# A change to a kernel

A Trainium2 kernel in raw Bass. Each change is traced through the code before it is run; then its result is given, and at the end why.

## The inputs

From the reference program:

~~~python
D_MODEL = 1024
BATCH = 1
SEQ = 512
DEPTH = 1
ATTN_HEADS = 8
ATTN_KV_HEADS = 2
ATTN_GROUP = ATTN_HEADS // ATTN_KV_HEADS
ATTN_HEAD_DIM = 64
ATTN_WIDTH = ATTN_HEADS * ATTN_HEAD_DIM
KV_WIDTH = ATTN_KV_HEADS * ATTN_HEAD_DIM
WINDOW = 128
ATTN_BLOCK = 128
HGRN_HEADS = 4
HGRN_DK = 128
HGRN_DV = 128
HGRN_WIDTH = HGRN_HEADS * HGRN_DK
HGRN_V_WIDTH = HGRN_HEADS * HGRN_DV
HGRN_CHUNK = 32
N_BRANCHES = 2
IN_WIDTH = ATTN_WIDTH + 2 * KV_WIDTH + 2 * HGRN_WIDTH + 2 * HGRN_V_WIDTH + N_BRANCHES * D_MODEL
PEER_HEADS = 8
PEER_N_KEYS = 128
PEER_N_EXPERTS = PEER_N_KEYS * PEER_N_KEYS
PEER_KEY_DIM = 128
PEER_TOPK = 16
PEER_TOKEN_BLOCK = 128
EPS = 1e-6
MASK_VALUE = -1e30
NSA_HEADS = 8
NSA_KV_GROUPS = 2
NSA_HPG = NSA_HEADS // NSA_KV_GROUPS
NSA_HEAD_DIM = 64
NSA_WIDTH = NSA_HEADS * NSA_HEAD_DIM
NSA_KV_WIDTH = NSA_KV_GROUPS * NSA_HEAD_DIM
CMP_BLOCK = 32
CMP_STRIDE = 16
CMP_HIDDEN = 128
SLC_BLOCK = 64
SLC_TOPK = 16
WINDOW_2 = 512
N_BRANCH = 3
MLA_HEADS = 8
def setup_inputs(seed=0):
    out = dict(first_inputs(seed))
    for name, value in second_inputs(seed + 1).items():
        if name != "x":
            out[name + "_2"] = value
    return out
def setup_inputs(seed=0):
    import zlib
    import numpy as np
    out = dict(_drawn_inputs(seed))
    spreads = {}
    factors = {'hgrn_lb_logits': 4.482,
     'hgrn_norm_g': 3.29,
     'norm_final_g': 2.875,
     'ada_b_2': 8.0,
     'norm_g_2': 8.0,
     'cmp_pos_2': 8.0,
     'cmp_k_w1_2': 6.258,
     'cmp_k_w2_2': 5.691,
     'q_norm_g_2': 8.0,
     'w_q_up_2': 2.933,
     'kv_norm_g_2': 8.0,
     'final_norm_g_2': 2.843}
    for name, (base, spread) in spreads.items():
        noise = np.random.default_rng([zlib.crc32(name.encode()), seed]).standard_normal(out[name].shape)
        drawn = base * np.exp(spread * noise) if base else spread * noise
        out[name] = __import__('jax').numpy.asarray(drawn.astype(out[name].dtype))
    for name, factor in factors.items():
        out[name] = (out[name] * factor).astype(out[name].dtype)
    return out
~~~

## The kernel

This version passes the check below. Parts that the changes do not touch are left out, as marked.

~~~python
from contextlib import ExitStack
import numpy as np
import concourse.bass as bass
from concourse import mybir
F32 = mybir.dt.float32
F32R = mybir.dt.float32r
BF16 = mybir.dt.bfloat16
I32 = mybir.dt.int32
U32 = mybir.dt.uint32
ALU = mybir.AluOpType
ACT = mybir.ActivationFunctionType
AX = mybir.AxisListType
P = 128
T = 512
NT = T // P
D = 1024
KD = D // P
HEADS = 8
# ... lines 19 to 21 left out
EXP_N = 128
TOPK = 16
# ... lines 24 to 53 left out
def program(nc, io):
    top = ExitStack()
    def sb(stack, name, shape, dt=F32):
        return stack.enter_context(nc.sbuf_tensor(name, shape, dt))
# ... lines 58 to 60 left out
        used.update(s.num for s in out)
# ... lines 62 to 72 left out
    ps = top.enter_context(nc.psum_tensor("ps", [P, 8, 512], F32))
# ... lines 74 to 81 left out
    def cst(name):
        a, w = CST[name]
        return cf[:, a:a + w]
# ... lines 85 to 98 left out
    class Turner:
        def __init__(self):
            self.loaded = [top.enter_context(nc.semaphore(f"tn_loaded{k}")) for k in range(3)]
            self.stored = [top.enter_context(nc.semaphore(f"tn_stored{k}")) for k in range(3)]
            self.turned = top.enter_context(nc.semaphore("tn_turned"))
# ... lines 104 to 109 left out
        def load(self, sp):
            j, n = self.n_load, len(self.src) * self.unit
            if j - self.first >= n:
                sp.wait_ge(self.turned, j - n + self.unit)
# ... lines 114 to 119 left out
        def after(self, sp):
            j = self.n_store
            k = (j - self.first) // self.unit % len(self.dst)
            sp.wait_ge(self.turned, j + self.unit)
            rows = u_rows[j * EXP_N:(j + self.unit) * EXP_N]
            for q in range(4):
                sp.dma_start(rows[:, q * 256:(q + 1) * 256].rearrange("(b l) d -> l b d", l=32),
                             self.dst[k][32 * q:32 * q + 32].rearrange("l j b k d -> l (j b) (k d)")).then_inc(self.stored[k], 16)
# ... lines 128 to 135 left out
        def turn(self, v):
# ... lines 137 to 144 left out
            nc.vector.transpose(self.dst[b][:, x], self.src[a][:, x].rearrange("p k (b l) -> p b k l", b=4)).then_inc(self.turned, 1)
# ... lines 146 to 157 left out
    class Weights:
# ... lines 159 to 167 left out
        def make_hi(self, act, i):
            act.wait_ge(self.loaded[i % RING], 16 * (i // RING + 1))
            nc.scalar.activation(self.hi[:, i % 2], self.raw[:, i % RING], ACT.Copy).then_inc(self.hi_ready, 1)
        def make_lo(self, pool, i):
            pool.wait_ge(self.hi_ready, i + 1)
            nc.gpsimd.tensor_tensor(self.lo[:, i % 2], self.raw[:, i % RING], self.hi[:, i % 2].bitcast(F32),
                                    ALU.subtract).then_inc(self.lo_ready, 1)
    def norm_stage(name, src, kt, mean, gain, shift=None, dst_hi=None, dst_lo=None, dst=None, ahead=None, store=None, keep=None):
        with ExitStack() as st:
# ... lines 177 to 186 left out
            if ahead is not None or store is not None:
                @block.sync
                def _(sp):
# ... lines 190 to 193 left out
                    if store is not None:
                        for k in range(kt):
                            sp.wait_ge(y_ready, k + 1)
                            sp.dma_start(store[:, k], dst[:, k]).then_inc(stored, 16)
                        sp.wait_ge(stored, 16 * kt)
            @block.scalar
            def _(act):
# ... lines 201 to 208 left out
                nc.scalar.activation(rstd[:], ps[:, 0], ACT.Sqrt, bias=cst("eps")).then_inc(root_ready, 1)
                if dst is None:
                    for k in range(kt):
                        act.wait_ge(y_ready, k + 1)
                        nc.scalar.activation(both(dst_hi[:, k]), normed(k), ACT.Copy).then_inc(hi_ready, 1)
# ... lines 214 to 219 left out
            def _(v):
                step = Chain(v, dve)
                def make_lo(k):
                    nc.vector.tensor_tensor(both(dst_lo[:, k]), normed(k), both(dst_hi[:, k]).bitcast(F32), ALU.subtract).then_inc(lo_dve, 1)
# ... lines 224 to 243 left out
            if dst is None:
                @block.gpsimd
                def _(pool):
# ... lines 247 to 249 left out
                    for k in range(0, kt, 2):
                        pool.wait_ge(hi_ready, k + 1)
                        nc.gpsimd.tensor_tensor(both(dst_lo[:, k]), normed(k), both(dst_hi[:, k]).bitcast(F32),
                                                ALU.subtract).then_inc(lo_pool, 1)
# ... lines 254 to 350 left out
    def attention_stage(name, jobs, units, chunks=NT, turns=0):
# ... lines 352 to 354 left out
        with ExitStack() as st:
# ... lines 356 to 360 left out
            scores_ready, negmax_ready, exp_ready, prob_ready, turned, copied, pv_done, unit_out, dve, sinkexp = sems(
# ... lines 362 to 374 left out
            def _(pe):
                def pv(g):
# ... lines 377 to 380 left out
                    pe.wait_ge(copied, last_job[g] + 1)
# ... lines 382 to 386 left out
                for i in range(n + 4):
# ... lines 388 to 399 left out
                    if i >= 3 and i - 3 < n:
# ... lines 401 to 403 left out
                        if j >= NPT:
                            pe.wait_ge(copied, j - NPT + 1)
# ... lines 406 to 408 left out
                        mm.then_inc(turned, 1)
# ... lines 410 to 450 left out
            def _(act):
                def copy(j):
                    job = jobs[j]
                    g = job["group"]
                    act.wait_ge(turned, j + 1)
# ... lines 456 to 459 left out
                    nc.scalar.activation(ptT[:, g % 2, c0:c0 + chunks, q * P:(q + 1) * P],
                                         ps[:, 3 + j % NPT, 0:chunks * P].rearrange("p (c q) -> p c q", c=chunks),
                                         ACT.Copy).then_inc(copied, 1)
                for j in range(n + 2):
                    if j < n:
                        job = jobs[j]
                        act.wait_ge(negmax_ready, j + 1)
                        if j >= NPB:
                            act.wait_ge(turned, j - NPB + 1)
# ... lines 469 to 505 left out
        for i, (name, dst) in enumerate(panels):
# ... lines 507 to 535 left out
    def running_sum(_, chain):
        src, dst = bA, bB
        for s in (1, 2, 4, 8, 16):
# ... lines 539 to 542 left out
            src, dst = dst, src
# ... lines 544 to 567 left out
    turned, last_turn = with_turns([("v", vt[:])] + [(f"hv {i}", hv[:, i]) for i in range(4)], hg[:, 2:4])
# ... lines 569 to 647 left out
    with ExitStack() as st:
        tok = sb(st, "kdec_tok", [P, HG, NT, P])
        NST = 8
# ... lines 651 to 653 left out
        S = dict(zip(names, sems(st, " ".join("hg_" + x for x in names))))
# ... lines 655 to 661 left out
        def _(act):
            for t in range(NT):
                act.wait_ge(S["turned"], t + 1)
                nc.scalar.activation(tok[:, :, t], ps[:, t % 2].rearrange("p (h d) -> p h d", h=HG), ACT.Copy).then_inc(S["tokc"], 1)
            for t in range(NT):
                act.wait_ge(S["o"], t + 1)
                nc.scalar.activation(hf[:, :, t * P:(t + 1) * P], ps[:, 6 + t % 2].rearrange("p (h s) -> p h s", h=HG),
                                     ACT.Copy).then_inc(S["oe"], 1)
        @block.vector
        def _(v):
# ... lines 672 to 674 left out
            for c in range(NC_):
                if c % 4 == 0:
# ... lines 677 to 680 left out
                    for h in range(HG):
                        ins = nc.vector.copy_predicated(at[:, t % 2, h], cst("hgrn_mask").bitcast(I32),
                                                        ps[:, 2 + t % 2, h * P:(h + 1) * P])
                    ins.then_inc(S["am"], 1)
                if c < NC_ - 1:
# ... lines 686 to 688 left out
                    if (c + 1) % 4 == 0 and c + 1 >= NST:
                        v.wait_ge(S["o"], (c + 1 - NST) // 4 + 1)
                    for h in range(HG):
# ... lines 692 to 694 left out
                        else:
                            ins = nc.vector.scalar_tensor_tensor(
                                out=state[:, (c + 1) % NST, h], in0=state[:, c % NST, h],
                                scalar=eb[:, h, c * CHUNK + CHUNK - 1:(c + 1) * CHUNK], in1=d, op0=ALU.mult, op1=ALU.add)
# ... lines 699 to 701 left out
        def _(pe):
            for t in range(NT):
# ... lines 704 to 707 left out
                mm.then_inc(S["turned"], 1)
# ... lines 709 to 723 left out
            def out(t):
# ... lines 725 to 728 left out
                for h in range(HG):
                    bank = ps[:, 6 + t % 2, h * P:(h + 1) * P]
                    nc.tensor.matmul(bank, hv[:, h, t], at[:, t % 2, h], start=True, stop=False, skip_group_check=True)
                    for c in range(4 * t, 4 * t + 4):
                        if c:
                            s = slice(CHUNK * (c % 4), CHUNK * (c % 4) + CHUNK)
                            mm = nc.tensor.matmul(bank[:, s], state[:, c % NST, h], hq[:, h, c * CHUNK:(c + 1) * CHUNK],
# ... lines 736 to 745 left out
    with ExitStack() as st:
# ... lines 747 to 750 left out
        S = dict(zip(names, sems(st, " ".join("hn_" + x for x in names))))
        block = st.enter_context(nc.Block())
        @block.scalar
        def _(act):
            nc.scalar.activation(sq[:], hf[:], ACT.Square).then_inc(S["sq"], 1)
            for h in range(HG):
# ... lines 757 to 759 left out
                nc.scalar.activation(rt[:, h % 2], ps[:, h], ACT.Sqrt, bias=cst("eps")).then_inc(S["root"], 1)
            for h in range(HG):
                act.wait_ge(S["y"], h + 1)
                nc.scalar.activation(y_hi[:, 4 + h], hg[:, h], ACT.Copy).then_inc(S["hi"], 1)
        @block.tensor
        def _(pe):
            pe.wait_ge(S["sq"], 1)
            for h in range(HG):
                nc.tensor.matmul(ps[:, h], cst("mean128"), sq[:, h], start=True, stop=True).then_inc(S["mean"], 1)
        @block.vector
        def _(v):
            step = Chain(v, S["dve"])
            for h in range(HG):
                v.wait_ge(S["root"], h + 1)
                step(nc.vector.reciprocal(rt[:, h % 2], rt[:, h % 2]))
                step(nc.vector.scalar_tensor_tensor(out=yt[:, h % 2], in0=hf[:, h], scalar=vec("hgrn_norm_g"),
                                                    in1=rt[:, h % 2], op0=ALU.mult, op1=ALU.mult))
                nc.vector.tensor_tensor(hg[:, h], hg[:, h], yt[:, h % 2], ALU.mult).then_inc(S["y"], 1)
            for h in range(HG):
                v.wait_ge(S["hi"], h + 1)
                nc.vector.tensor_tensor(y_lo[:, 4 + h], hg[:, h], y_hi[:, 4 + h].bitcast(F32), ALU.subtract).then_inc(S["lo"], 1)
# ... lines 781 to 783 left out
    with ExitStack() as st:
        ga = sb(st, "ga", [P, 2, T])
        gh = sb(st, "gh", [P, 2, T])
        part = sb(st, "part", [P, 2, T])
# ... lines 788 to 790 left out
        def merge_a(m):
            return lambda bank, chain: nc.vector.tensor_tensor(part[:, m % 2], bank, ga[:, m % 2], ALU.mult)
        def merge_h(m):
            def f(bank, chain):
                chain(nc.vector.tensor_tensor(gh[:, m % 2], bank, gh[:, m % 2], ALU.mult))
                chain(nc.vector.tensor_tensor(part[:, m % 2], part[:, m % 2], gh[:, m % 2], ALU.add))
                chain(nc.vector.tensor_copy(m_hi[:, m], part[:, m % 2]))
                return nc.vector.tensor_tensor(m_lo[:, m], part[:, m % 2], m_hi[:, m].bitcast(F32), ALU.subtract)
# ... lines 799 to 806 left out
        for m in range(KD):
            specs.append(dict(kind="T", src=(m_hi, m_lo, ALLK), on="dve", after=[31],
                              evac=lambda bank, chain, m=m: nc.vector.tensor_tensor(xT[:, m], bank, xT[:, m], ALU.add)))
# ... lines 810 to 823 left out
    HP = 2 * HEADS
    NPICK = HEADS * TOPK
    ND = 2
    TD = ND * P
    NG = NT - ND
    val = sb(pr, "val", [P, NT, HEADS, 2, TOPK])
    idx = sb(pr, "idx", [P, NT, HEADS, 2, TOPK], U32)
    rows_n2 = sb(pr, "rows_n2", [P, 2, KD, TD])
    expert = sb(pr, "expert", [P, NG, NPICK], U32)
    gate = sb(pr, "gate", [P, NT, HEADS, TOPK])
    i1T = sb(pr, "i1T", [P, TD])
    i2T = sb(pr, "i2T", [P, TD])
    gT = sb(pr, "gT", [P, TD])
    def top16(chain, n, src, values, where, rest):
        width = src(0).shape[-1]
        for half in range(2):
# ... lines 840 to 845 left out
            if half == 0:
                for r in range(n):
                    ins = nc.vector.match_replace(rest[:, r, 0:width], values(r)[:, s], src(r), -3.0e38)
                src = lambda r: rest[:, r, 0:width]
                chain(ins)
        return ins
    with ExitStack() as stq:
        NQ = 4
        q_ring = sb(stq, "q_ring", [P, NQ, T])
        keys = sb(stq, "keys", [P, HP, EXP_N])
        rest_q = sb(stq, "rest_q", [P, NT, EXP_N])
# ... lines 857 to 866 left out
        def rank(i):
            return lambda bank, chain: top16(chain, NT, lambda t: bank[:, t * P:(t + 1) * P],
                                             lambda t: val[:, t, i // 2, i % 2], lambda t: idx[:, t, i // 2, i % 2], rest_q)
# ... lines 870 to 874 left out
        norm_stage("n2", xT, KD, cst("mean1024"), lambda k: vec("norm_ffn_g", k), dst_hi=act_hi, dst_lo=act_lo, ahead=weights, keep=rows_n2)
# ... lines 876 to 880 left out
        for kind, i in order:
            if kind == "q":
                pre = [place["s", i - NQ]] if i >= NQ else []
                specs.append(use("T", "act", a_copy(q_ring[:, i % NQ]), pre=pre))
            else:
                specs.append(dict(kind="X", pe=scores(i), on="dve", evac=rank(i), after=[place["q", i]]))
        tsrc = sb(stq, "tsrc3", [P, 2, 2, KD, P])
        tdst = sb(stq, "tdst3", [P, 2, 2, 4, KD, 32])
        turner.begin([tsrc[:, k] for k in range(2)], [tdst[:, k] for k in range(2)], 2, T_PQ)
        panel_stage("pq", PAN["peerq"], with_side(specs, lambda u, s: 1 * (s["on"] == "dve")), weights=weights)
        with nc.Block() as block:
            @block.sync
            def _(sp):
                turner.drain(sp)
# ... lines 895 to 913 stand in the diff
            for n, w in names:
                size[n] = (at, w)
# ... lines 916 to 926 stand in the diff
            at += w
        w_rank = at - x0
        at = x0
        for n, w in (("stage", 2 * EXP_N * TS), ("rowm", 2 * TB * EXP_N), ("colm", 2 * TB * EXP_N)):
            size[n] = (at, w)
            at += w
        w_gates = at - x0
        at = x0
        for n, w in (("vd", RJ * D), ("gj", 2 * GB * TD), ("ulate", (NU - U_EARLY) * D), ("vlate", 4 * D)):
            size[n] = (at, w)
            at += w
        w_late = at - x0
        size["ada_w"] = (size["park"][0], 8 * D)
        size["ada_row"] = (size["park"][0] + 8 * D, 2 * T)
        arena = sb(st, "arena", [P, x0 + max(w_rank, w_gates, w_late)])
        def cut(name, dt=F32):
            a, w = size[name]
            x = arena[:, a:a + w]
            return x if dt == F32 else x.bitcast(dt)
        hrows = cut("hrows").rearrange("p (t d) -> p t d", d=D)
        ud = cut("ud").rearrange("p (r k e) -> p r k e", r=RJ, e=P)
        junk = cut("junk", BF16).rearrange("p (x d) -> p x d", d=D)
        acc = cut("acc").rearrange("p (t d) -> p t d", d=D)
        park = cut("park").rearrange("p (r t) -> p r t", t=TD)
# ... lines 951 to 959 stand in the diff
        best = cut("best").rearrange("p (h k) -> p h k", h=HEADS)
        pos = cut("pos", U32).rearrange("p (h k) -> p h k", h=HEADS)
        posh = cut("posh", U32).rearrange("p (a h k) -> p a h k", a=2, h=HEADS)
        posx = cut("posx").rearrange("p (a n) -> p a n", a=4)
        posf = cut("posf").rearrange("p (a n) -> p a n", a=2)
        ptile = cut("ptile").rearrange("p (x a n) -> p x a n", x=2, a=2)
        turn_in = cut("turn_in").rearrange("p (a t n) -> p a t n", a=2, t=ND)
        stage = cut("stage").rearrange("p (b c t) -> p b c t", b=2, c=EXP_N)
        rowm = cut("rowm").rearrange("p (b x e) -> p b x e", b=2, x=TB)
        colm = cut("colm").rearrange("p (b x e) -> p b x e", b=2, x=TB)
        vd = cut("vd").rearrange("p (r d) -> p r d", r=RJ)
        gj = cut("gj").rearrange("p (r s c t) -> p r s c t", r=2, s=NST, c=GB)
        gates_m = gates.rearrange("c r t -> (c r t)")[0:NST * P * EXP_N * TS].rearrange("(s r c t) -> s r c t", s=NST, r=P, c=EXP_N)
        ada_w = cut("ada_w").rearrange("p (x i k e) -> p x i k e", x=2, i=4, k=KD)
        ada_row = cut("ada_row")[0:1].rearrange("p (x n) -> p x n", x=2)
        c_act = sb(st, "c_act", [P, KD])
        out_ab = cut("park")[:, 0:ND * D].rearrange("p (t d) -> p t d", d=D)
        gsum = sb(st, "gsum", [P, NT, HEADS])
# ... lines 978 to 984 stand in the diff
        stored = sems(st, "gx_stored0 gx_stored1")
        ada_loaded = sems(st, "gx_ada_loaded0 gx_ada_loaded1")
        u_landed = sems(st, " ".join(f"gx_u_landed{k}" for k in range(NU)))
        v_landed = sems(st, " ".join(f"gx_v_landed{k}" for k in range(NV)))
        ud_landed = sems(st, " ".join(f"gx_ud_landed{k}" for k in range(RJ)))
        vd_landed = sems(st, " ".join(f"gx_vd_landed{k}" for k in range(RJ)))
        gj_landed = sems(st, " ".join(f"gx_gj_landed{k}" for k in range(2)))
        block = st.enter_context(nc.Block())
        v_rows = io["v"].rearrange("c r d -> (c r) d")
        @block.sync
        def _(sp):
            def load_u(j):
                if j >= RJ:
                    sp.wait_ge(S["h"], j - RJ + 1)
                sp.dma_start(ud[:, j % RJ], io["u"][j]).then_inc(ud_landed[j % RJ], 16)
            for j in range(RJ):
                load_u(j)
            for g in range(6):
                if g >= 2:
# ... lines 1004 to 1012 stand in the diff
                sp.wait_ge(stored[b], 16 * NST // 2)
            for j in range(EXP_N):
                if j % GB == 0:
                    b = j // GB
                    if b >= 2:
                        sp.wait_ge(S["w"], (b - 1) * GB)
                    sp.dma_start(gj[:, b % 2], gates_m[:, :, j:j + GB].rearrange("s r c t -> r s (c t)")).then_inc(gj_landed[b % 2], 16)
                if j >= RJ:
                    sp.wait_ge(S["out"], j - RJ + 1)
                sp.dma_start(vd[:, j % RJ], io["v"][j]).then_inc(vd_landed[j % RJ], 16)
                if j + NPK < EXP_N:
                    load_u(j + NPK)
        @block.gpsimd
        def _(pool):
            def fetch(dst, table, n, landed):
                t, k = divmod(n, NPICK)
                nc.gpsimd.indirect_dma_start(
                    out=dst, out_offset=None, in_=table,
                    in_offset=bass.IndirectOffsetOnAxis(ap=expert[:, t, k:k + 1], axis=0)).then_inc(landed, 16)
            def fetch_u(n):
                if n % NPICK == 0:
                    pool.wait_ge(S["expert"], n // NPICK + 1)
                if n == U_EARLY:
                    for b in range(2):
                        pool.wait_ge(stored[b], 16 * NST // 2)
                if n >= NU:
                    pool.wait_ge(S["dot"], n - NU + 1)
                fetch(u_slot[n % NU], u_rows, n, u_landed[n % NU])
            def fetch_v(n):
                if n == 0:
                    pool.wait_ge(S["hrows"], NG)
                if n >= NV:
                    pool.wait_ge(S["pv"], n - NV + 1)
                fetch(v_slot[n % NV], v_rows, n, v_landed[n % NV])
            for n in range(U_EARLY):
                fetch_u(n)
                if n >= LAG:
                    fetch_v(n - LAG)
            for n in range(U_EARLY, NP_ + LAG):
                if n < NP_:
                    fetch_u(n)
                fetch_v(n - LAG)
        @block.vector
        def _(v):
# ... lines 1057 to 1063 stand in the diff
                                                  val[:, t, :, 0, a0:a1].unsqueeze(3).broadcast_to(shape),
                                                  val[:, t, :, 1, 0:nb].unsqueeze(2).broadcast_to(shape), ALU.add)
                step(ins)
                step(top16(step, HEADS, lambda h: cand[:, h], lambda h: best[:, h], lambda h: pos[:, h], rest))
                nc.vector.tensor_tensor(gate[:, t], best, best[:, :, 0:1].broadcast_to([P, HEADS, TOPK]),
                                        ALU.subtract).then_inc(S["shifted"], 1)
                nc.vector.tensor_scalar(posh[:, 0], pos, 4, None, ALU.logical_shift_right)
                nc.vector.tensor_copy(posx[:, 2], pos.rearrange("p h k -> p (h k)"))
                step(nc.vector.tensor_scalar(posh[:, 1], pos, 2, None, ALU.logical_shift_right))
                step(nc.vector.tensor_copy(posx[:, 0:2], posh.rearrange("p a h k -> p a (h k)")))
                step(nc.vector.tensor_scalar(posx[:, 1], posx[:, 1], 12.0, None, ALU.subtract))
                step(nc.vector.tensor_tensor(posf[:, 0], posx[:, 0], posx[:, 1], ALU.max))
                step(nc.vector.tensor_scalar(posx[:, 3], posf[:, 0], 4.0, 48.0, ALU.mult, ALU.add))
# ... lines 1077 to 1091 stand in the diff
                step(nc.vector.tensor_reduce(gsum[:, t], gate[:, t], AX.X, ALU.add))
# ... lines 1093 to 1102 stand in the diff
                    step(ins)
                    nc.vector.scalar_tensor_tensor(out=expert[:, t - ND], in0=ptile[:, x % 2, 1], scalar=float(EXP_N), in1=ptile[:, x % 2, 0],
                                                   op0=ALU.mult, op1=ALU.add).then_inc(S["expert"], 1)
            for x in range(NT):
                rank(x)
                if x:
                    finish(x - 1)
            finish(NT - 1)
            a, b = VEC["ada_b"][0], VEC["norm_g_2"][0]
            v.wait_ge(S["ada_columns"], 6)
            step(nc.vector.tensor_tensor(mod[:], ps[:, 7, 0:24], vecs[:, a:a + 24], ALU.add))
            step(nc.vector.tensor_scalar(gain2[:], mod[:, 8:16], 1.0, None, ALU.add))
            nc.vector.tensor_tensor(gain2[:], gain2[:], vecs[:, b:b + KD], ALU.mult)
            v.wait_ge(S["turned"], 1)
            for a, dst in enumerate((i1T, i2T, gT)):
                ins = nc.vector.tensor_copy(dst[:], ps[:, 4 + a, 0:TD])
            ins.then_inc(S["copied_t"], 1)
            v.wait_ge(S["copied_t"], 1)
            iota = cst("iota")
            for n in range(NSTEP):
                if n >= 2:
                    v.wait_ge(S["built"], n - 1)
                s = slice(n * TB, (n + 1) * TB)
                nc.vector.tensor_tensor(rowm[:, n % 2], iota.unsqueeze(1).broadcast_to([P, TB, EXP_N]),
                                        i1T[:, s].unsqueeze(2).broadcast_to([P, TB, EXP_N]), ALU.is_equal).then_inc(S["rowhot"], 1)
                for x in range(TB):
                    c = n * TB + x
                    ins = nc.vector.tensor_scalar(colm[:, n % 2, x], iota, i2T[:, c:c + 1], gT[:, c:c + 1], ALU.is_equal, ALU.mult)
                ins.then_inc(S["colhot"], 1)
            def weigh_panel(j):
                v.wait_ge(S["dgelu"], j + 1)
                b = j // GB
                v.wait_ge(gj_landed[b % 2], 16 * (b // 2 + 1))
                w = park[:, j % NPK].rearrange("p (s t) -> p s t", s=NST)
                nc.vector.tensor_tensor(w, w, gj[:, b % 2, :, j % GB], ALU.mult).then_inc(S["w"], 1)
            def dot(n):
                g, x = divmod(n, G)
                if n == 0:
                    v.wait_ge(S["hrows"], NG)
                if x == 0 and g >= 2:
                    v.wait_ge(S["gelu"], g - 1)
                v.wait_ge(u_landed[n % NU], 16 * (n // NU + 1))
                if n >= 2:
                    v.wait_ge(S["dot"], n - 1)
                nc.vector.tensor_tensor_reduce(out=junk[:, n % 2], in0=u_slot[n % NU], in1=hrows[:, n // NPICK], scale=1.0, scalar=0.0,
                                               op0=ALU.mult, op1=ALU.add, accum_out=dots[:, g % 2, x:x + 1]).then_inc(S["dot"], 1)
            def weigh(g):
                t, k = ND + g // PERT, G * (g % PERT)
# ... lines 1151 to 1155 left out
            def add_row(n):
                t, k = divmod(n, NPICK)
                g, x = divmod(n, G)
                v.wait_ge(S["weight"], g + 1)
                v.wait_ge(v_landed[n % NV], 16 * (n // NV + 1))
                row, by, out = v_slot[n % NV], wt[:, g % 3, x:x + 1], acc[:, t]
                if k == 0:
                    nc.vector.tensor_scalar(out, row, by, None, ALU.mult).then_inc(S["pv"], 1)
                else:
                    v.wait_ge(S["pv"], n)
                    nc.vector.scalar_tensor_tensor(out=out, in0=row, scalar=by, in1=out, op0=ALU.mult, op1=ALU.add).then_inc(S["pv"], 1)
            def add(x):
                t = (ND, 0, 1, ND + 1)[x]
                v.wait_ge(S["oturn"], x + 1)
                for c in range(2):
                    dst = xT[:, 4 * c:4 * c + 4, t * P:(t + 1) * P]
                    ins = nc.vector.tensor_tensor(dst, ps[:, 2 - 2 * (x % 2) + c].rearrange("p (m q) -> p m q", m=4), dst, ALU.add)
                ins.then_inc(S["oadd"], 1)
            weigh_panel(0)
            for g in range(EXP_N + 2):
                if g + 1 < EXP_N:
                    weigh_panel(g + 1)
                for x in range(G):
                    if g >= 2:
                        add_row(G * (g - 2) + x)
                    if g < EXP_N:
                        dot(G * g + x)
                if 1 <= g <= EXP_N:
                    weigh(g - 1)
                if g == PERT + 8:
                    add(0)
            for x in range(1, NT):
                add(x)
        @block.scalar
        def _(act):
            for t in range(NG):
                act.wait_ge(S["hturn"], t + 1)
                for c in range(2):
                    ins = nc.scalar.activation(hrows[:, t].rearrange("p (q k l) -> p k q l", q=4, l=32)[:, 4 * c:4 * c + 4],
                                               ps[:, 4 + 2 * t + c].rearrange("p (k q l) -> p k q l", k=4, l=32), ACT.Copy)
                ins.then_inc(S["hrows"], 1)
            def gate_exp(x):
                t = ORD[x]
                act.wait_ge(S["shifted"], x + 1)
                nc.scalar.activation(gate[:, t], gate[:, t], ACT.Exp).then_inc(S["expd"], 1)
            a = VEC["c"][0]
            nc.scalar.activation(c_act[:], vecs[:, a:a + KD], ACT.Silu).then_inc(S["c_act"], 1)
            for g in range(6):
                act.wait_ge(S["ada_rows"], g + 1)
                if g >= 2:
                    act.wait_ge(S["ada_columns"], g - 1)
                nc.scalar.activation(ada_row[:, g % 2], ps[0:1, 2 + g % 2], ACT.Copy).then_inc(S["ada_copied"], 1)
                if g in (2, 5):
                    gate_exp(0 if g == 2 else 1)
            def panel(j):
                act.wait_ge(S["h"], j + 1)
                if j == 0:
                    act.wait_ge(S["ada_columns"], 6)
# ... lines 1214 to 1220 stand in the diff
            for n in range(NSTEP):
                act.wait_ge(S["built"], n + 1)
# ... lines 1223 to 1230 stand in the diff
                    act.wait_ge(S["weight"], j - 1)
                nc.scalar.activation(ge[:, j % 2], dots[:, j % 2], ACT.Gelu).then_inc(S["gelu"], 1)
                if j + NPK < EXP_N:
                    panel(j + NPK)
            act.wait_ge(S["out"], EXP_N)
            for t in range(ND):
                for c in range(2):
                    ins = nc.scalar.activation(out_ab[:, t, c * T:(c + 1) * T], ps[:, 4 + 2 * t + c], ACT.Copy)
                ins.then_inc(S["osum"], 1)
        @block.tensor
        def _(pe):
            for t in range(NG):
                for m in range(KD):
# ... lines 1244 to 1256 stand in the diff
                if j == 0:
                    pe.wait_ge(S["copied_t"], 1)
                for t in range(ND):
                    for c in range(2):
                        mm = nc.tensor.matmul(ps[:, 4 + 2 * t + c], park[:, j % NPK, t * P:(t + 1) * P], vd[:, j % RJ, c * T:(c + 1) * T],
                                              start=j == 0, stop=j == EXP_N - 1)
                mm.then_inc(S["out"], 1)
            def turn(a, src):
                for t in range(ND):
                    mm = nc.tensor.transpose(ps[:, 4 + a, t * P:(t + 1) * P], src(t), ident)
                return mm
            def turn_out(x):
                t = (ND, 0, 1, ND + 1)[x]
                if x >= 2:
                    pe.wait_ge(S["oadd"], x - 1)
                if t < ND:
                    pe.wait_ge(S["osum"], t + 1)
                    if x == 1:
                        pe.wait_ge(S["dgelu"], EXP_N)
                else:
                    pe.wait_ge(S["pv"], (t - ND + 1) * NPICK)
                src = out_ab[:, t] if t < ND else acc[:, t - ND]
# ... lines 1279 to 1281 left out
            pe.wait_ge(S["hrows"], NG)
            pe.wait_ge(S["c_act"], 1)
            def columns(g):
                pe.wait_ge(S["ada_copied"], g + 1)
                for i in range(4):
                    mm = nc.tensor.matmul(ps[:, 7, 4 * g + i:4 * g + i + 1], ada_row[:, g % 2, i * P:(i + 1) * P], ident[0:1, 0:1],
                                          start=True, stop=True)
                mm.then_inc(S["ada_columns"], 1)
            for g in range(6):
                pe.wait_ge(ada_loaded[g % 2], 64 * (g // 2 + 1))
                if g >= 2:
                    pe.wait_ge(S["ada_copied"], g - 1)
                for k in range(KD):
                    mm = nc.tensor.matmul(ps[0:1, 2 + g % 2], c_act[:, k:k + 1], ada_w[:, g % 2, :, k], start=k == 0, stop=k == KD - 1)
                mm.then_inc(S["ada_rows"], 1)
# ... lines 1297 to 1303 stand in the diff
            turn(1, lambda t: turn_in[:, 1, t])
            pe.wait_ge(S["gates"], ND + 1)
            turn(2, lambda t: gate[:, t].rearrange("p h k -> p (h k)")).then_inc(S["turned"], 1)
            for n in range(NSTEP):
                pe.wait_ge(S["rowhot"], n + 1)
                pe.wait_ge(S["colhot"], n + 1)
                if n >= 2:
                    pe.wait_ge(S["copied"], n - 1)
# ... lines 1312 to 1317 stand in the diff
                if j + NPK < EXP_N:
                    hidden(j + NPK)
                if j == PERT + 6:
                    turn_out(0)
            for x in range(1, NT):
                turn_out(x)
    pr.close()
    recycle()
    if io["stop"] == "peer":
        return
    act_hi = sb(top, "act_hi2", [P, KD, T], F32R)
    act_lo = sb(top, "act_lo2", [P, KD, T], F32R)
    act_src = (act_hi, act_lo, ALLK)
    norm_stage("nf", xT, KD, cst("mean1024"), lambda k: vec("norm_final_g", k), dst=xT)
# ... lines 1332 to 1342 left out
    with ExitStack() as st:
# ... lines 1344 to 1368 left out
        def angles(inv):
            def f(_, chain):
                chain.eng.wait_ge(pos_loaded, 16)
                chain(nc.vector.tensor_copy(tmp[:, 0], posi[:]))
                for k in range(2):
                    ins = nc.vector.tensor_scalar(ang[:, k], tmp[:, 0], cst(inv), None, ALU.mult)
                chain(ins)
                for k in range(2):
                    ins = nc.vector.tensor_scalar(turn[:, k], ang[:, k], 1 / TWO_PI, 0.25 * k, ALU.mult, ALU.add)
                chain(ins)
                chain(nc.vector.tensor_scalar(turn[:], turn[:], MAGIC, MAGIC, ALU.add, ALU.subtract))
                for c in (C1, C2, C3):
                    chain(nc.vector.scalar_tensor_tensor(out=ang[:], in0=turn[:], scalar=-c, in1=ang[:], op0=ALU.mult, op1=ALU.add))
                chain(nc.vector.tensor_scalar(ang[:, 1], ang[:, 1], float(np.pi / 2), None, ALU.add))
# ... lines 1383 to 1386 left out
        def rotated(x, rows=slice(0, P), k=0, slot=0):
            def f(bank, chain):
                nc.vector.tensor_tensor(tmp[rows, slot], bank[rows], tabs[rows, k], ALU.mult)
                chain(nc.vector.tensor_tensor(x, x, tabs[rows, k + 1], ALU.mult))
                return nc.vector.tensor_tensor(x, x, tmp[rows, slot], ALU.add)
            return f
        def rope_use(name, x, of, slot):
            return emit("rope " + name, "dve", lambda bank: nc.tensor.matmul(bank, cst("rot64"), x, start=True, stop=True),
                        rotated(x, slot=slot), [of], "sin64", of)
        def blocks(a, src):
            def f(bank, chain):
                chain.eng.wait_ge(cmp_loaded, 48)
                for parity in range(2):
                    rows = slice(64 * parity, 64 * parity + 64)
                    for g in range(2):
                        of = (src if g == parity else bank)[rows].rearrange("p (n s two) -> p two s n", s=8, two=2)[:, parity]
                        for half in range(2):
                            pairs = slice(8 * half, 8 * half + 8)
                            ins = nc.vector.tensor_tensor(kb[rows, a, pairs, g], of[:, :, half:half + NCMP],
                                                          cpos[rows, pairs].unsqueeze(2).broadcast_to([64, 8, NCMP]), ALU.add)
                return ins
            return f
        def exchanged(src):
            return lambda bank: nc.tensor.matmul(bank, cst("exchange"), src[:], start=True, stop=True)
# ... lines 1411 to 1416 left out
        def hidden(bank, chain):
            for a in range(2):
                ins = nc.scalar.activation(hid[:, a, :, 0:NCMP], bank[:, a * 64:a * 64 + 2 * NCMP].rearrange("p (g n) -> p g n", g=2), ACT.Silu)
            return ins
# ... lines 1421 to 1429 left out
        def rope_cmp(bank, chain):
# ... lines 1431 to 1433 left out
            return nc.vector.tensor_tensor(kcr[:, 0:NCMP], kcr[:, 0:NCMP], ktmp[:, 0:NCMP], ALU.add)
# ... lines 1435 to 1443 left out
        def cmp_less_max(q, g):
            def f(bank, chain):
                s4 = bank[:, 0:128].rearrange("p (h k) -> p h k", h=4)
                top = stat[:, q, 0, 4 * g:4 * g + 4]
                chain(nc.vector.tensor_reduce(top, s4, AX.X, ALU.max))
                return nc.vector.tensor_tensor(sc[:, q, 4 * g:4 * g + 4], s4, top.unsqueeze(2).broadcast_to([P, 4, 32]), ALU.subtract)
            return f
        def cmp_normed(_, chain):
            flat_stat = lambda i: stat[:, :, i]
            chain(nc.vector.tensor_reduce(flat_stat(1), sc[:], AX.X, ALU.add))
            chain(nc.vector.reciprocal(flat_stat(2), flat_stat(1)))
            gates = glt[:, :, 0:24].rearrange("p q (h b) -> p q h b", b=3)[:, :, :, 0]
            nc.vector.tensor_tensor(flat_stat(3), flat_stat(2), gates, ALU.mult)
            mask = cst("cmp_mask").rearrange("p (q k) -> p q k", q=NT).unsqueeze(2).broadcast_to([P, NT, 8, 32])
            chain(nc.vector.tensor_tensor(sc[:], sc[:], mask, ALU.mult))
            return nc.vector.tensor_tensor(sc[:], sc[:], stat[:, :, 3].unsqueeze(3).broadcast_to([P, NT, 8, 32]), ALU.mult)
# ... lines 1460 to 1465 left out
        def latent_mean(sq, mean):
            def f(bank):
                for k, x in enumerate(sq):
                    mm = nc.tensor.matmul(bank, cst(mean), x, start=k == 0, stop=k == len(sq) - 1)
# ... lines 1470 to 1478 left out
        def root_of(dst):
            return lambda bank, c: nc.scalar.activation(dst, bank, ACT.Sqrt, bias=cst("eps"))
# ... lines 1481 to 1489 left out
        specs += [emit("hidden", "act", first_layer, hidden, ["kb", "vb"], "clear")]
# ... lines 1491 to 1493 left out
        specs += [emit("cmp keys", "dve", cmp_keys, lambda bank, c: nc.vector.tensor_copy(kcr[:], bank[:, 0:32]), ["hidden"]),
                  emit("cmp values", "dve", cmp_values, lambda bank, c: nc.vector.tensor_copy(vcr[:].rearrange("p g d -> p (g d)"), bank[:, 0:128]),
                       ["hidden"])]
        specs += [use("T", "dve", v_copy(kr2[:]), name="kr"), rope_use("ks", ks2[:], "ks", 0),
                  emit("rope cmp", "dve", lambda bank: nc.tensor.matmul(bank[:, 0:32], cst("rot64"), kcr[:], start=True, stop=True),
# ... lines 1499 to 1507 left out
        specs += [emit("rope kr", "dve", lambda bank: nc.tensor.matmul(bank[rope_kr], cst("rot32")[rope_kr], kr2[rope_kr], start=True, stop=True),
# ... lines 1509 to 1521 left out
        specs += [emit(f"cmp turned {g}", "act", cmp_turn(g), lambda bank, c, g=g: nc.scalar.activation(pcT[:, g], bank, ACT.Copy), ["cmp normed"])
# ... lines 1523 to 1525 left out
        norm_stage("n3", xT, KD, cst("mean1024"), lambda k: gain2[:, k:k + 1], shift=lambda k: mod[:, k:k + 1],
# ... lines 1527 to 1534 left out
    with ExitStack() as st:
# ... lines 1536 to 1539 left out
        with nc.Block() as block:
# ... lines 1541 to 1549 left out
            def _(pe):
                pe.wait_ge(ld, 32)
                def rotate(h):
# ... lines 1553 to 1555 left out
                    nc.tensor.matmul(ps[64:96, 6 + h % 2], cst("rot32")[64:96], qm[64:96, h], start=True, stop=True).then_inc(rt, 1)
# ... lines 1557 to 1573 left out
            def _(act):
                for h in range(HEADS):
                    act.wait_ge(qp, h + 1)
                    nc.scalar.activation(qm[0:96, h], ps[0:96, h % 2], ACT.Copy).then_inc(qe, 1)
                    act.wait_ge(kp, h + 1)
                    nc.scalar.activation(km[0:64, h], ps[0:64, 2 + h % 2], ACT.Copy).then_inc(ke, 1)
                for t in range(NT):
                    act.wait_ge(vp, t + 1)
                    nc.scalar.activation(vm[:, t], ps[:, 4 + t % 2], ACT.Copy).then_inc(ve, 1)
            @block.vector
            def _(v):
                step = Chain(v, dve)
                r = slice(64, 96)
                for h in range(HEADS):
# ... lines 1588 to 1590 left out
                    nc.vector.tensor_tensor(qm[r, h], qm[r, h], tmp[r, h % 2], ALU.add).then_inc(ap, 1)
# ... lines 1592 to 1697 left out
def lay_out(a):
# ... lines 1699 to 1703 left out
    part = [w[:, o[i]:o[i + 1]] for i in range(9)]
# ... lines 1705 to 1713 left out
    part = [w[:, o[i]:o[i + 1]] for i in range(13)]
# ... lines 1715 to 1749 left out
def build(nc, shapes, stop=""):
    io = {"stop": stop}
    for name, (shape, dt) in shapes.items():
        io[name] = nc.dram_tensor("in_" + name, shape, dt, kind="ExternalInput").ap()
    io["out"] = nc.dram_tensor("out_0", [P, KD, T], F32, kind="ExternalOutput").ap()
    io["gates"] = nc.dram_tensor("gates", [EXP_N, P, T], F32, kind="Internal").ap()
# ... lines 1756 to 1764 left out
~~~

## The check

Each version is built for the chip and then run in the instruction-level simulator with its race detector on. The run must end, and the outputs must be finite and agree with the reference within bounds. A version can fail by a data race, a semaphore race, a deadlock, NaN or inf, wrong values, a read of memory that it has not written, or a refusal by the build. The simulator fills memory that was never written with NaN and refuses most reads of bytes that still belong to an earlier tile. The race detector takes semaphore waits and drains, with what follows from them, as order. Queue order serves between TensorE's matmuls and transposes, except in the row-tile case below; on another engine it does not order a compute instruction's write after an earlier compute instruction's read, whatever the distance. It also counts as data races, when nothing orders them, two engines on one PSUM bank and 32-partition quadrant, reads included; two matmuls from different row tiles of one tiling mode into one bank and quadrant; and two Pool instructions in which different Q7 cores both read or both write the same 16 partitions, the cores being counted from each operand's start partition. A wait on an engine's compute instruction covers its earlier compute instructions. Most reads of SBUF or PSUM bytes last written under another tensor's name are refused, padding included.

## Change 1, to the kernel above

~~~diff
--- before.py
+++ after.py
@@ -895,19 +895,21 @@
     acts.close()
     gates = io["gates"]
     with ExitStack() as st:
-        NU, NV = 6, 10
-        U_EARLY, V_EARLY = 4, 2
+        NU, U_EARLY = 8, 6
         LAG = 2
         G = 2
         NP_ = NG * NPICK
         PERT = NPICK // G
         RJ = 3
         GB = 4
-        NPK = 47
+        NPK_A, NPK_B = 16, 16
+        NPK = NPK_A + NPK_B
         TB, TS = 4, 32
         NSTEP, PER, NST = TD // TB, TS // TB, TD // TS
+        BETWEEN, PART = NSTEP // NPK_B, 2
         ORD = list(range(ND, ND + 1)) + list(range(ND)) + list(range(ND + 1, NT))
         NCAND = 4 * TOPK + 4 * (TOPK - 4)
+        STRIDE = 8.0 * EXP_N
         size = {}
         def layout(names):
             at = 0
@@ -916,11 +918,11 @@
                 at += w
             return at
         W_FIX = layout([("hrows", NG * D), ("ud", RJ * D), ("junk", D), ("acc", NG * D), ("urow", U_EARLY * D),
-                        ("park", NPK * TD), ("turn_in", 2 * ND * NPICK)])
+                        ("vrow", 2 * D), ("park", NPK * TD), ("turn_in", 2 * ND * NPICK)])
         top_of = {}
         x0 = W_FIX
         at = x0
-        for n, w in (("onehot", 2 * 2 * HEADS * TOPK * TOPK), ("idf", 2 * HEADS * 2 * TOPK), ("rest", HEADS * NCAND), ("cand", HEADS * NCAND),
+        for n, w in (("far", 2 * 2 * HEADS * TOPK * TOPK), ("idf", 2 * HEADS * 2 * TOPK), ("rest", HEADS * NCAND), ("cand", HEADS * NCAND),
                      ("best", HEADS * TOPK), ("pos", HEADS * TOPK), ("posh", 2 * HEADS * TOPK), ("posx", 4 * HEADS * TOPK),
                      ("posf", 2 * HEADS * TOPK), ("ptile", 2 * 2 * NPICK)):
             size[n] = (at, w)
@@ -951,9 +953,10 @@
         u_slot = [cut("urow")[:, k * D:(k + 1) * D] for k in range(U_EARLY)]
         u_slot += [cut("ulate")[:, k * D:(k + 1) * D] for k in range(NU - U_EARLY)]
         v_slot = [rows_n2[:, 1, 4 * k:4 * k + 4].rearrange("p k t -> p (k t)") for k in range(2)]
+        v_slot += [cut("vrow")[:, k * D:(k + 1) * D] for k in range(2)]
         v_slot += [cut("vlate")[:, k * D:(k + 1) * D] for k in range(4)]
         NV = len(v_slot)
-        onehot = cut("onehot").rearrange("p (x a h k j) -> p x a h k j", x=2, a=2, h=HEADS, k=TOPK)
+        far = cut("far").rearrange("p (x a h k j) -> p x a h k j", x=2, a=2, h=HEADS, k=TOPK)
         idf = cut("idf").rearrange("p (x h a k) -> p x h a k", x=2, h=HEADS, a=2)
         rest = cut("rest").rearrange("p (h c) -> p h c", h=HEADS)
         cand = cut("cand").rearrange("p (h c) -> p h c", h=HEADS)
@@ -978,7 +981,7 @@
         dots = sb(st, "dots", [P, 2, G])
         ge = sb(st, "ge", [P, 2, G])
         wt = sb(st, "wt", [P, 3, G])
-        names = ("eq shifted expd gates expert picked turned copied_t dve rowhot colhot built copied "
+        names = ("shifted expd gates expert picked turned copied_t dve rowhot colhot built copied "
                  "hturn hrows dot gelu weight pv h dgelu w out osum oturn oadd "
                  "c_act ada_rows ada_copied ada_columns")
         S = dict(zip(names.split(), sems(st, " ".join("gx_" + x for x in names.split()))))
@@ -1004,9 +1007,11 @@
                     sp.wait_ge(S["ada_rows"], g - 1)
                 for i in range(4):
                     sp.dma_start(ada_w[:, g % 2, i], io["panels"][PAN["ada"] + 4 * g + i]).then_inc(ada_loaded[g % 2], 16)
-            for j in range(RJ, NPK):
+            for j in range(RJ, NPK_A + RJ):
                 load_u(j)
             for s in range(NST):
+                for j in range(NPK_A + RJ + s * NPK_B // NST, min(NPK, NPK_A + RJ + (s + 1) * NPK_B // NST)):
+                    load_u(j)
                 sp.wait_ge(S["copied"], (s + 1) * PER)
                 sp.dma_start(gates_m[s], stage[:, s % 2]).then_inc(stored[s % 2], 16)
             for b in range(2):
@@ -1057,7 +1062,10 @@
             step = Chain(v, S["dve"])
             def rank(x):
                 t = ORD[x]
-                nc.vector.tensor_copy(idf[:, x % 2], idx[:, t])
+                step(nc.vector.tensor_copy(idf[:, x % 2], idx[:, t]))
+                nc.vector.scalar_tensor_tensor(out=idf[:, x % 2].rearrange("p h a k -> p (h a) k"),
+                                               in0=cst("iota16").unsqueeze(1).broadcast_to([P, 2 * HEADS, TOPK]), scalar=STRIDE,
+                                               in1=idf[:, x % 2].rearrange("p h a k -> p (h a) k"), op0=ALU.mult, op1=ALU.add)
                 for a0, a1, nb, at in ((0, 4, TOPK, 0), (4, TOPK, 4, 4 * TOPK)):
                     shape = [P, HEADS, a1 - a0, nb]
                     ins = nc.vector.tensor_tensor(cand[:, :, at:at + (a1 - a0) * nb].rearrange("p h (a b) -> p h a b", b=nb),
@@ -1077,15 +1085,12 @@
                 step(nc.vector.scalar_tensor_tensor(out=posx[:, 3], in0=posf[:, 0], scalar=16.0, in1=posx[:, 3],
                                                     op0=ALU.mult, op1=ALU.min))
                 step(nc.vector.tensor_tensor(posf[:, 1], posx[:, 2], posx[:, 3], ALU.subtract))
+                step(nc.vector.tensor_scalar(posf[:], posf[:], STRIDE, None, ALU.mult))
                 for a in range(2):
-                    ins = nc.vector.tensor_tensor(onehot[:, x % 2, a].rearrange("p h k j -> p (h k) j"),
-                                                  posf[:, a].unsqueeze(2).broadcast_to([P, HEADS * TOPK, TOPK]),
-                                                  cst("iota16").unsqueeze(1).broadcast_to([P, HEADS * TOPK, TOPK]), ALU.is_equal)
+                    ins = nc.vector.tensor_tensor(far[:, x % 2, a], idf[:, x % 2, :, a].unsqueeze(2).broadcast_to([P, HEADS, TOPK, TOPK]),
+                                                  posf[:, a].rearrange("p (h k) -> p h k", h=HEADS).unsqueeze(3).broadcast_to(
+                                                      [P, HEADS, TOPK, TOPK]), ALU.subtract)
                 step(ins)
-                for a in range(2):
-                    ins = nc.vector.tensor_tensor(onehot[:, x % 2, a], onehot[:, x % 2, a],
-                                                  idf[:, x % 2, :, a].unsqueeze(2).broadcast_to([P, HEADS, TOPK, TOPK]), ALU.mult)
-                ins.then_inc(S["eq"], 1)
             def finish(x):
                 t = ORD[x]
                 v.wait_ge(S["expd"], x + 1)
@@ -1093,10 +1098,10 @@
                 step(nc.vector.reciprocal(gsum[:, t], gsum[:, t]))
                 nc.vector.tensor_tensor(gate[:, t], gate[:, t], gsum[:, t].unsqueeze(2).broadcast_to([P, HEADS, TOPK]),
                                         ALU.mult).then_inc(S["gates"], 1)
-                v.wait_ge(S["eq"], x + 1)
                 for a in range(2):
                     dst = turn_in[:, a, t] if t < ND else ptile[:, x % 2, a]
-                    ins = nc.vector.tensor_reduce(dst, onehot[:, x % 2, a].rearrange("p h k j -> p (h k) j"), AX.X, ALU.add)
+                    ins = nc.vector.tensor_reduce(dst, far[:, x % 2, a].rearrange("p h k j -> p (h k) j"), AX.X, ALU.min,
+                                                  apply_absolute_value=True)
                 if t < ND:
                     ins.then_inc(S["picked"], 1)
                 else:
@@ -1214,7 +1219,7 @@
                 if j >= NPK:
                     act.wait_ge(S["out"], j - NPK + 1)
                 nc.scalar.activation(park[:, j % NPK], ps[:, j % 2, 0:TD], ACT.Gelu).then_inc(S["dgelu"], 1)
-            for j in range(NPK):
+            for j in range(NPK_A):
                 panel(j)
                 if j in (5, 13):
                     gate_exp(2 if j == 5 else 3)
@@ -1223,8 +1228,11 @@
                 s = n // PER
                 if n % PER == 0 and s >= 2:
                     act.wait_ge(stored[s % 2], 16 * (s // 2))
-                nc.scalar.activation(stage[:, s % 2, :, n % PER * TB:(n % PER + 1) * TB].rearrange("p c t -> p t c"),
-                                     ps[:, 2 + n % 2].rearrange("p (t c) -> p t c", t=TB), ACT.Copy).then_inc(S["copied"], 1)
+                nc.scalar.activation(stage[:, s % 2, :, n % PER * TB:(n % PER + 1) * TB],
+                                     ps[:, 2 + n % 2].rearrange("p (t c) -> p c t", t=TB), ACT.Copy).then_inc(S["copied"], 1)
+                if n % BETWEEN == 0 and n:
+                    panel(NPK_A + n // BETWEEN - 1)
+            panel(NPK - 1)
             for j in range(EXP_N):
                 act.wait_ge(S["dot"], G * (j + 1))
                 if j >= 2:
@@ -1244,13 +1252,15 @@
                     mm = nc.tensor.transpose(ps[:, 4 + 2 * t + m // 4, (m % 4) * P:(m % 4 + 1) * P],
                                              rows_n2[:, 1, m, t * P:(t + 1) * P], ident)
                 mm.then_inc(S["hturn"], 1)
-            def hidden(j):
-                pe.wait_ge(ud_landed[j % RJ], 16 * (j // RJ + 1))
-                if j >= 2:
-                    pe.wait_ge(S["dgelu"], j - 1)
-                for k in range(KD):
+            def hidden(j, part=range(KD)):
+                if part[0] == 0:
+                    pe.wait_ge(ud_landed[j % RJ], 16 * (j // RJ + 1))
+                    if j >= 2:
+                        pe.wait_ge(S["dgelu"], j - 1)
+                for k in part:
                     mm = nc.tensor.matmul(ps[:, j % 2, 0:TD], ud[:, j % RJ, k], rows_n2[:, 0, k], start=k == 0, stop=k == KD - 1)
-                mm.then_inc(S["h"], 1)
+                if part[-1] == KD - 1:
+                    mm.then_inc(S["h"], 1)
             def outputs(j):
                 pe.wait_ge(S["w"], j + 1)
                 pe.wait_ge(vd_landed[j % RJ], 16 * (j // RJ + 1))
@@ -1297,7 +1307,7 @@
                 if g:
                     columns(g - 1)
             columns(5)
-            for j in range(NPK):
+            for j in range(NPK_A):
                 hidden(j)
             pe.wait_ge(S["picked"], ND)
             turn(0, lambda t: turn_in[:, 0, t])
@@ -1312,6 +1322,9 @@
                 for x in range(TB):
                     mm = nc.tensor.matmul(ps[:, 2 + n % 2, x * P:(x + 1) * P], rowm[:, n % 2, x], colm[:, n % 2, x], start=True, stop=True)
                 mm.then_inc(S["built"], 1)
+                if n % PART == PART - 1:
+                    k = KD // (BETWEEN // PART) * (n % BETWEEN // PART)
+                    hidden(NPK_A + n // BETWEEN, range(k, k + KD // (BETWEEN // PART)))
             pe.wait_ge(S["copied"], NSTEP)
             for j in range(EXP_N):
                 outputs(j)
~~~

### Trace

1. Hunks in order.
- Constants: NU 6→8, U_EARLY 4→6, NPK 47→32 (16+16); BETWEEN = 64/16 = 4, PART = 2, STRIDE = 1024.
- Layout: urow grows to 6·D, new "vrow" 2·D, park becomes 32·TD, "onehot" is renamed "far" at the same size.
- Slots: v_slot gains two vrow pieces, so NV = 8.
- Semaphores: "eq" is gone; u_landed and v_landed have 8 each.
- sync: loads up to j = 18, then two per stage store.
- vector rank: idf gets j·1024 added, posf is multiplied by 1024, far = idf − posf. finish: minimum of absolute values; the eq wait is gone.
- scalar: 16 panels before the gates, the rest among them; the stage copy has its pattern written the other way round.
- tensor: `hidden` takes a part, issued among the gate steps on banks 0/1.

2. Space. NSTEP = 256/4 = 64, PER = 8, NST = 8. W_FIX changes by +2048 (urow) +2048 (vrow) −3840 (park) = +256 words, or 1 KiB. w_rank stays the largest tail: 8192+512+896+896+128+128+256+512+256+512 = 12288, against w_gates 10240 and w_late 11264. The total of the other tensors cannot be formed from the printed lines, and the growth is small.

3. Which names borrow park's bytes? `size["ada_w"] = (size["park"][0], 8 * D)` takes 8192 words from park's start. `size["ada_row"] = (size["park"][0] + 8 * D, 2 * T)` takes the next 1024. Before the change park had 47·256 = 12032 words, so 9216 fitted. Now park has 32·256 = 8192 words. ada_w fills it exactly, and ada_row begins where park ends. The layout puts turn_in there, with 2·ND·NPICK = 2·2·128 = 512 words. After it comes x0 = W_FIX, whose first rank name is "far". So on partition 0:
- ada_row[:,0] (512 words) is exactly turn_in;
- ada_row[:,1] (512 words) is the first 512 words of far, that is far[:, 0, 0] for h = 0 and 1 (256 words each).

4. Does anything order the users of ada_row[:,1] and far[:,0,0]? The scalar engine writes with `nc.scalar.activation(ada_row[:, g % 2], ps[0:1, 2 + g % 2], ACT.Copy)` after `act.wait_ge(S["ada_rows"], g + 1)`. For g = 1 that is ada_rows ≥ 2, from TensorE, which waits for hrows, c_act, the ada_w DMA semaphore and, inside columns(0), ada_copied ≥ 1. None of these comes from the vector engine's rank.
The vector engine writes far in rank(0), x = 0, a = 0. Its printed waits up to there are its own Chain steps; no ada_copied or ada_columns appears. The vector engine's first wait on the scalar engine is `v.wait_ge(S["expd"], x + 1)` in finish, and finish(0) runs after rank(0) and rank(1). `v.wait_ge(S["ada_columns"], 6)` comes only after finish(3).
In the other direction, shifted is incremented before the far write and is first waited for by the scalar engine at g = 2, in gate_exp(0), after the g = 1 copy. So the g = 1 scalar write and the rank(0) vector write hit the same bytes of partition 0 with no order.

5. Could the overlap be harmless by coincidence of ranges? cut("ada_row") is `[0:1]`, partition 0, and far covers all 128 partitions. The arena is one tensor and the addresses are equal, so the two accesses really share bytes. TensorE also reads ada_row[:,1] in columns(1), (3) and (5), while rank(2) rewrites far[:,0]. rank(2) follows finish(0) and then finish(1)? Python order is rank(0), rank(1), finish(0), rank(2), finish(1), rank(3), finish(2), finish(3). Thus rank(2) has only expd ≥ 1 behind it. gate_exp(0) comes after the g = 2 copy; the g = 3 and g = 5 copies into slot 1 are unordered against rank(2) as well.

6. turn_in against ada_row[:,0]: x = 1 has t = ORD[1] = 0, so finish(1) writes turn_in after expd ≥ 2, issued after the scalar g = 5 copy. That copy had waited for ada_columns ≥ 4. columns(4), reading slot 0, is the fifth increment and is not covered. So a TensorE read can meet finish(1)'s write: a second unordered pair.

7. Values. If the g = 1 copy lands between rank(0) and finish(0), the minimum for partition 0 takes projected values and the expert index goes wrong. That is schedule dependent; the missing order is not.

8. The rest, briefly. Arithmetic: idf = idx + 1024·j with idx < 128, posf a multiple of 1024. The matching j gives idx, any other at least 897, so the minimum of absolute values selects it, exactly below 2^24. Removed eq: the `step(ins)` after far waits on the same engine, and finish reads far on that engine, so the wait is not missed. posf scaling is stepped before the read.

9. Loads and stalls. For store s, loads are j = 19+2s and 20+2s, needing h ≥ 18+2s, completed at n = 8s+7. The scalar engine needs store s only for n = 8(s+2), later, so no cycle. For s = 6 only j = 31; s = 7 is empty. Panel 16+m−1 runs after copy n = 4m and needs h ≥ 16+m, done at n = 4m−1. hidden(16+i) at n = 4i+1 needs dgelu ≥ 15+i, whose panel(14+i) follows copy n = 4(i−1); TensorE has waited for nothing later. The last panel(31) follows the loop, and hidden(31) ended at n = 63.

10. PSUM. The split hidden group stays open on bank 0 or 1 while gate matmuls start groups on banks 2/3. A zero region is one bank per the Trainium skill's PSUM page, so the partial sum survives. Early transfers: u slots 0–5 are urow, v 0–3 are rows_n2 and vrow; fetch_v(4) comes after fetch_u(6), which waits for the stores, so vlate is free.

11. Weighing. The schedule of panels and the new arithmetic hold. The shrunk park leaves ada_row lying over turn_in and far, with scalar writes and TensorE reads unordered against vector writes. The detector should meet this on every schedule, before any output comparison. The forecast is a data race.

Verdict before the run: it fails with a data race (chance of passing: 4 in 100).

### Result

The version failed with a data race.

~~~text
RaceCondition: Single-core race (core 0)
WRITE(arena) without proper synchronization with prior op WRITE(arena) which is DVE instruction #907, but this WRITE is only synchronized with DVE instructions through #851.
Prior Instruction I-8707 : DVE TensorTensor wait:S[gx_dve]>=14 out=[dt.float32@arena_set+25088:[[37376, 128], [1, 2048]]] in=[dt.float32@arena_set+33280:[[37376, 128], [32, 8], [0, 16], [1, 16]], dt.float32@arena_set+36608:[[37376, 128], [1, 128], [0, 16]]] op=AluOpType.subtract 
Current Instruction I-12059 : ACT Activation wait:S[gx_ada_rows]>=2 out=[dt.float32@arena_set+25088:[[37376, 1], [1, 512]]] in=[dt.float32@ps_set+1536:[[4096, 1], [1, 512]], 0, 1, 0] func=ActivationFunctionType.Copy  update:S[gx_ada_copied]++1
~~~

## Trying a fix

Steps 3 and 4 found it: ACT I-12059 writes ada_row slot 1 at arena word 25088 (16384 + 8192 + 512), where DVE I-8707 writes far. Moving both slots to acc, idle until add_row, also removes step 6's turn_in overlap.

~~~diff
--- before.py
+++ after.py
@@ -940,5 +940,5 @@
         w_late = at - x0
         size["ada_w"] = (size["park"][0], 8 * D)
-        size["ada_row"] = (size["park"][0] + 8 * D, 2 * T)
+        size["ada_row"] = (size["acc"][0], 2 * T)
         arena = sb(st, "arena", [P, x0 + max(w_rank, w_gates, w_late)])
         def cut(name, dt=F32):
~~~

ada_row takes 1024 of acc's 2048 words and adds no space. The first acc write, add_row(0), follows the vector engine's wait for ada_columns 6, which covers every columns read and, through ada_copied 6, every scalar write. ada_w still fits park exactly. What remains is a second fault behind the first: the split hidden groups, the absolute minimum or the extra row slots. Their recount holds, so a pass is likely. Chance of passing: 88 in 100.

The patched version passed the check.

The run confirms that the patch clears the race and that no second fault hid behind it in the simulator; the patched version was not run on a chip. The patch cures the fault: the scalar writes and TensorE reads of `ada_row` now end before the first write of `acc`, by waits already there. No order is added and no part of the change given up. `junk`, also 1024 words and first written by `dot(0)`, would have served too.

## Why change 1 failed

The rule, from the message and the Trainium skill's architecture page, is that two engines touching the same bytes, at least one of them writing, need an order between them that rests on semaphores. Before the change the 9216 borrowed words ended inside park's 12032, whose own first writer waits for `ada_columns` to reach 6. A chip could be harmed: the late copy can overwrite distances on partition 0, or the subtract can spoil `ada_row`.

The trace in hindsight. The forecast was right, and steps 3 and 4 decided it.

One detail of step 4 is false: `columns(0)`, with its `ada_copied` >= 1 wait, is issued after the g = 1 matmuls that raise `ada_rows` to 2, so it is not behind the g = 1 copy. The verdict does not rest on it. Step 9's clause that TensorE has waited for nothing later is false too: at n = 4i+1 it has waited for `copied` >= 4i, and the last copy counted, n = 4i−1, comes after panel(14+i). No cycle follows, since that copy and that panel need only TensorE work already issued. Step 6's second fault, TensorE's `columns(4)` read against `finish(1)` writing turn_in, is real by the code, but no message showed it. So are step 5's further pairs with `rank(2)`. The patched version has neither, as `ada_row` lies in `acc`. Its pass also settles the doubts of steps 8 to 10 for the simulator. Step 2 could not form the full space total; both builds allocated it.

To carry over. When a change shrinks a buffer whose start address is borrowed for other names, add up the borrowed extents against the new size, and check the waits between the borrowers and whatever now lies past its end.
